# A change to a kernel

A Trainium2 kernel in Tile. Each change is traced through the code before it is run; then its result is given, and at the end why.

## The inputs

From the reference program:

~~~python
D_MODEL = 2048
BATCH = 1
SEQ = 256
DEPTH = 1
HEAD_DIM = 64
BLOCK_Q = 128
SWA_HEADS = 16
SWA_KV_HEADS = 2
SWA_WINDOW = 128
NSA_HEADS = 16
NSA_KV_HEADS = 2
CMP_BLOCK = 32
CMP_STRIDE = 16
CMP_HIDDEN = 256
SEL_BLOCK = 64
SEL_TOPK = 16
SEL_LOCAL = 2
NSA_WINDOW = 512
REL_BUCKETS = 32
REL_MAX_DIST = 4096
REL_HEADS = SWA_HEADS + NSA_HEADS
MEM_LEN = 256
XA_HEADS = 4
XA_HEAD_DIM = 128
D_FF = 4 * D_MODEL
DN_ALPHA = (2.0 * DEPTH) ** 0.25
DN_BETA = (8.0 * DEPTH) ** -0.25
LN_EPS = 1e-5
NEG_INF = -1e30
FORCE_SCORE = 1e4
SPLIT_SIZES = (SWA_HEADS * HEAD_DIM, SWA_KV_HEADS * HEAD_DIM, SWA_KV_HEADS * HEAD_DIM, NSA_HEADS * HEAD_DIM,
               NSA_KV_HEADS * HEAD_DIM, NSA_KV_HEADS * HEAD_DIM, NSA_KV_HEADS * HEAD_DIM,
               NSA_KV_HEADS * HEAD_DIM, NSA_KV_HEADS * HEAD_DIM, NSA_KV_HEADS * HEAD_DIM,
               3 * NSA_HEADS, 2 * D_MODEL)
kernel_name = "hybrid_swa_sink_nsa_gated_deepnorm"
~~~

The reference program's inputs, by name, type and shape:

~~~text
x: float32 [1, 256, 2048]
mem: float32 [1, 256, 2048]
w_in: float32 [1, 2048, 7216]
attn_sinks: float32 [1, 16]
rel_bias_table: float32 [32, 32]
cmp_pos_k: float32 [1, 32, 64]
cmp_w1_k: float32 [1, 2048, 256]
cmp_w2_k: float32 [1, 256, 64]
cmp_pos_v: float32 [1, 32, 64]
cmp_w1_v: float32 [1, 2048, 256]
cmp_w2_v: float32 [1, 256, 64]
w_branch_swa: float32 [1, 1024, 2048]
w_branch_nsa: float32 [1, 1024, 2048]
w_mix_out: float32 [1, 2048, 2048]
ln1_g: float32 [1, 2048]
ln1_b: float32 [1, 2048]
xa_w_q: float32 [1, 2048, 512]
xa_w_kv: float32 [1, 2048, 1024]
xa_w_o: float32 [1, 512, 2048]
ln2_g: float32 [1, 2048]
ln2_b: float32 [1, 2048]
mlp_w1: float32 [1, 2048, 8192]
mlp_w2: float32 [1, 8192, 2048]
ln3_g: float32 [1, 2048]
ln3_b: float32 [1, 2048]
~~~

## The kernel

This version passes the check below. Parts that the changes do not touch are left out, as marked.

~~~python
import math
from contextlib import ExitStack
import numpy as np
import concourse.bass as bass
import concourse.tile as tile
from concourse import mybir
from concourse._compat import with_exitstack
from concourse.masks import make_identity
F32 = mybir.dt.float32
F32R = mybir.dt.float32r
AF = mybir.ActivationFunctionType
OP = mybir.AluOpType
AX = mybir.AxisListType.X
PSUM = bass.MemoryType.PSUM
P = 128
S = 256
D = 2048
KD = D // P
# ... lines 19 to 22 left out
COL_QA, COL_KA, COL_VA, COL_QB = 0, 1024, 1152, 1280
COL_KC, COL_KS = 2304, 2560
COL_GA, COL_GB = 3120, 5168
RAW_BUFS = 5
AHEAD = 3
CMP_AT = 7
CHUNK = 1072
def fp(ap):
    return ap.bitcast(F32)
class Chunk:
    def __init__(self, loads, n, mm, pre=None, with_split=None, post=None, cap=AHEAD, extra=None):
# ... lines 34 to 39 stand in the diff
    def add(self, gen, label):
        self.active.append([gen, label, next(gen)])
    def job(self, gen, label):
        self.jobs.append((gen, label))
    def phase(self, which):
        if which == "pe":
            self.slots += 1
        if which == "pe" and self.jobs and not (self.jobs[0][1] == "nsa" and self.slots % 6 == 0):
            gen, label = self.jobs.pop(0)
            self.add(gen, label)
# ... lines 50 to 56 left out
    def require(self, *labels):
        while any(i[1] in labels for i in self.active) or any(j[1] in labels for j in self.jobs):
            self.phase("ev")
            self.phase("pe")
    def take(self, name):
        while name in self.locks:
            yield "pe"
        self.locks.add(name)
# ... lines 65 to 67 left out
def layer(ctx: ExitStack, tc: tile.TileContext, x, mem, w_in, attn_sinks, rel_bias_table,
          cmp_pos_k, cmp_w1_k, cmp_w2_k, cmp_pos_v, cmp_w1_v, cmp_w2_v, w_branch_swa, w_branch_nsa,
          w_mix_out, ln1_g, ln1_b, xa_w_q, xa_w_kv, xa_w_o, ln2_g, ln2_b, mlp_w1, mlp_w2, ln3_g, ln3_b,
# ... lines 71 to 73 left out
    x, mem, w_in, out = x[0], mem[0], w_in[0], out[0]
    side = Side()
    box = {}
    const = ctx.enter_context(tc.tile_pool(name="const", bufs=1))
    stream = ctx.enter_context(tc.tile_pool(name="stream", bufs=1))
    big = ctx.enter_context(tc.tile_pool(name="big", bufs=1))
    psum = ctx.enter_context(tc.tile_pool(name="psum", bufs=1, space=PSUM))
    def slot(i, shape, dt, name):
        return big.tile(shape, dt, tag=f"T{i}", name=name)
    def bank(tag, name, shape=(P, 512), bufs=None):
        return psum.tile(list(shape), F32, tag=tag, name=name, bufs=bufs or (4 if tag == "acc" else 1))
    idle = const.tile([P, P], F32R, name="idle")
    nc.vector.memset(fp(idle), 0.0)
    def keep_warm(n, tag):
        if n:
            ps = bank(tag, "warm")
# ... lines 90 to 102 left out
    chunks = []
    evac_first = set()
    def two(ap):
        return ap.rearrange("p (a b) -> p a b", a=2)
    state = {"load": 0, "split": 0}
    raws, hs, ls, consumed = {}, {}, {}, set()
    def emit_load():
        c = state["load"]
        raw = stream.tile([P, CHUNK], F32, tag="raw", name="raw", bufs=RAW_BUFS)
        for dst, src in chunks[c].loads:
# ... lines 113 to 163 left out
    def mm_w(acc, xh, xl, h, l, first, last, opens=None, closes=None, cols=None):
# ... lines 165 to 172 left out
    def block_x(w, kt, n0, n, lhs, evac, tags=("acc",) * 4, pre=None, pres=None, with_split=None, rows_last=0, extra=()):
# ... lines 174 to 176 left out
        box = {}
        chunkwise = rows_last < 6
        for k0 in range(0, kt, a_k):
            def mm(h, l, k0=k0):
                if k0 == 0:
                    tiles = [bank(tags[j], "acc") for j in range(2 * nb)]
                    box["acc"] = {(s, b): tiles[s * nb + b][:, :bw] for s in range(2) for b in range(nb)}
                if rows_last and k0 >= kt - rows_last:
                    held = box.setdefault("held", [])
                    held.append((k0, h, l))
                    if chunkwise and k0 < kt - 1:
                        for b in range(nb):
                            mm_rows(held[-1:], 0, b)
                    if k0 == kt - 1:
                        for s in range(2):
                            for b in range(nb):
                                mm_rows(held[-1:] if s == 0 and chunkwise else held, s, b)
                                evac({(s, b): box["acc"][s, b]})
                    return
                for a in range(a_k):
                    k = k0 + a
                    xh, xl = lhs(k)
                    mm_x(box["acc"], lambda s: xh[:, s * P:(s + 1) * P], lambda s: xl[:, s * P:(s + 1) * P],
                         h, l, [(a * n + b * bw, a * n + (b + 1) * bw) for b in range(nb)], k == 0, k == kt - 1)
            def mm_rows(held, s, b):
                a = box["acc"][s, b]
                for k, h, l in held:
# ... lines 204 to 207 left out
                    nc.tensor.matmul(a, lhsT=xl, rhs=h, start=False, stop=k == kt - 1)
            def post():
                evac({(s, b): box["acc"][s, b] for s in range(2) for b in range(nb)})
            if a_k == 1:
                loads = [(lambda r: r[:, :n], row_src(w, k0, n0, n))]
            else:
                loads = [(lambda r: r[:, :1024].rearrange("p (a n) -> p a n", a=a_k),
                          w[k0 * P:(k0 + a_k) * P, n0:n0 + n].rearrange("(a p) n -> p a n", p=P))]
            chunks.append(Chunk(loads, 1024, mm, pre=pres[k0] if pres else pre if k0 == 0 else None,
                                with_split=(lambda k0=k0: with_split(k0, a_k)) if with_split else None,
# ... lines 218 to 223 stand in the diff
        box = {}
        for k0 in range(0, KD, a_k):
            def mm(h, l, k0=k0):
                if k0 == 0:
                    tiles = [bank(tags[j], "acc") for j in range((nt + 1) // 2)]
                    box["t"] = tiles
                    box["acc"] = [tiles[t // 2][:, (t % 2) * S:(t % 2 + 1) * S] for t in range(nt)]
                for a in range(a_k):
                    k = k0 + a
                    xh, xl = rhs(k)
                    mm_w(box["acc"], xh, xl, h[:, a * n:(a + 1) * n], l[:, a * n:(a + 1) * n], k == 0, k == KD - 1)
            def post():
                evac(box["t"])
            if a_k == 1:
                loads = [(lambda r: r[:, :n], row_src(w, k0, n0, n))]
            else:
                loads = [(lambda r: r[:, :1024].rearrange("p (a n) -> p a n", a=a_k),
                          w[k0 * P:(k0 + a_k) * P, n0:n0 + n].rearrange("(a p) n -> p a n", p=P))]
            chunks.append(Chunk(loads, 1024, mm, pre=pre if k0 == 0 else None,
                                post=post if k0 + a_k == KD else None))
    flip = {"n": 0}
    def copy_any(out_, in_, scale=None):
        flip["n"] ^= 1
        if flip["n"]:
            if scale is None:
                nc.scalar.copy(out_, in_)
            else:
                nc.scalar.mul(out_, in_, scale)
        else:
            if scale is None:
                nc.vector.tensor_copy(out_, in_)
            else:
                nc.vector.tensor_scalar(out_, in_, scale, None, op0=OP.mult)
    def hilo(h_ap, l_ap, src, scale=None):
        if scale is None:
            nc.scalar.copy(h_ap, src)
            nc.vector.tensor_sub(l_ap, src, fp(h_ap))
# ... lines 261 to 267 stand in the diff
            ps = bank(tag, "tr")
            for k in range(2):
                for s in range(2):
# ... lines 271 to 285 stand in the diff
    tab = pa.tile([32, 32], F32, name="tab")
    early = slot(3, [P, 4096], F32, "early")
    kraw = early[:, :768].rearrange("p (i s) -> p i s", i=3)
    oneh, umsk, usb = (early[:32, 768 + 384 * i:1152 + 384 * i] for i in range(3))
    posd = [early[:32, 1920 + P * i:2048 + P * i] for i in range(2)]
# ... lines 291 to 294 left out
    post = early[:, 3904:3968].rearrange("p (i c) -> p i c", i=2)
# ... lines 296 to 303 left out
    for i, pos in enumerate((cmp_pos_k, cmp_pos_v)):
# ... lines 305 to 310 left out
    def load_bias(u):
        t = pa.tile([P, 4, S], F32, tag="tbias", name="tbias", bufs=2)
# ... lines 313 to 316 left out
    def small_start():
        for _ in range(4):
            yield "pe"
        yield from side.take("mi")
        ps = bank("mi", "ups")
        nc.tensor.matmul(ps[:32, :384], lhsT=tab, rhs=oneh, start=True, stop=True)
        for i in range(2):
            nc.tensor.transpose(ps[:, 384 + 32 * i:416 + 32 * i], posd[i], ident[:32, :32])
        yield "ev"
        nc.vector.tensor_add(usb, ps[:32, :384], umsk)
        nc.vector.tensor_copy(post, ps[:, 384:448].rearrange("p (i j) -> p i j", i=2))
        side.give("mi")
# ... lines 329 to 339 left out
    blk = slot(2, [P, 2, KD, 32], F32, "blk")
    bst = slot(4, [P, KD, P], F32R, "bst")
# ... lines 342 to 344 left out
    nc.gpsimd.memset(blk, 0.0)
    hid = {}
    kc = pa.tile([P, 2, 2, 16], F32R, name="kc")
    vcs = pa.tile([P, 2, P], F32R, name="vcs")
    bdh = pa.tile([P, 4, P], F32R, name="bdh")
# ... lines 350 to 357 stand in the diff
            return ap.rearrange("p (a n) -> p a n", a=2)
        return [(lambda r: halves(r[:, :1024])[:, :, :P], halves(rows[:, COL_KA:COL_KA + 256])),
                (lambda r: r[:, 128:384], rows[:, COL_KC:COL_KC + 256]),
                (lambda r: halves(r[:, 384:896])[:, :, :P], halves(rows[:, COL_KS:COL_KS + 256])),
                (lambda r: r[:, 944:1072], rows[:, COL_KS + 256:COL_KS + 384]),
                (lambda r: r[:, 768:944], rows[:, COL_KS + 384:COL_KS + 560])]
    cbox = {}
    def stacks():
        for i, (kh, kl, c0) in enumerate(((kah, kal, 0), (ksh, ksl, 0), (ksh, ksl, S))):
            for g in range(2):
                src = kraw[64 * g:64 * g + 64, i, :]
                for half in (g, 1 - g):
                    o = slice(64 * half, 64 * half + 64)
                    nc.scalar.mul(kh[o, g, c0:c0 + S], src, 0.125)
                same = fp(kh[64 * g:64 * g + 64, g, c0:c0 + S])
                for half in (g, 1 - g):
                    o = slice(64 * half, 64 * half + 64)
                    nc.vector.scalar_tensor_tensor(kl[o, g, c0:c0 + S], src, 0.125, same, op0=OP.mult,
                                                   op1=OP.subtract)
                yield "ev"
        nc.vector.tensor_scalar(gt, gt, 1.0, 0.5, op0=OP.add, op1=OP.mult)
    def compress_blocks():
        cps = cbox["c"]
        for i in range(2):
            v = cps[:, i * S:(i + 1) * S].rearrange("p (c j t) -> p t j c", j=8, t=2)
            pv = post[:, i, :].rearrange("p (j t) -> p t j", t=2)
            for g in range(2):
                gr = slice(64 * g, 64 * g + 64)
# ... lines 386 to 410 left out
    def make_c():
        for k in range(KD):
            def mm(h, l, k=k):
                if k == 0:
                    cbox["acc"] = [bank("acc", "acc") for _ in range(4)]
                    cbox["c"] = bank("o", "acc")
                a = cbox["acc"]
                xh, xl = xk(k)
                first, last = k == 0, k == KD - 1
                mm_x({(0, 0): a[0][:, :432], (1, 0): a[1][:, :432]},
                     lambda s: xh[:, s * P:(s + 1) * P], lambda s: xl[:, s * P:(s + 1) * P], h, l, [(512, 944)],
                     first, last)
                outs = [a[2][:, :S], cbox["c"][:, :S], cbox["c"][:, S:], a[2][:, S:], a[3][:, :S]]
                mm_w(outs, xh, xl, h, l, first, last, (0, 1, 4), (2, 3, 4), (0, 128, 256, 384, 944))
            def post():
                a = cbox["acc"]
                evac_c({"x0": a[0][:, :432], "x1": a[1][:, :432], "w0": a[2], "w1": a[3]})
            chunks.append(Chunk(kv_loads(k), 1072, mm, post=post if k == KD - 1 else None))
    def make_cmp():
        def chunk(i, k0):
            def mm(h, l):
                if i == 0 and k0 == 0:
                    hid["ps"] = bank("lg", "hid")
                o = hid["ps"][:, i * S:(i + 1) * S]
                for a in range(4):
                    k = k0 + a
                    for part in (h, l):
                        nc.tensor.matmul(o, lhsT=bst[:, k, :], rhs=part[:, a * S:(a + 1) * S],
                                         start=k == 0 and part is h, stop=k == KD - 1 and part is l)
            w1 = (cmp_w1_k, cmp_w1_v)[i][0]
            return Chunk([(lambda r: r[:, :1024].rearrange("p (a n) -> p a n", a=4),
                           w1[k0 * P:(k0 + 4) * P, :].rearrange("(a p) n -> p a n", p=P))], 1024, mm,
                         pre=lambda: side.require("cblk"),
                         post=(lambda: side.add(compress(), "compress")) if i == 1 and k0 == KD - 4 else None)
        return [chunk(i, k0) for i in range(2) for k0 in range(0, KD, 4)]
    def compress():
# ... lines 447 to 449 left out
        nc.vector.tensor_copy(hs_[:, S:], hid["ps"][:, S:])
        yield "pe"
        yield from side.take("mi")
        ps = [bank("mi", "hidt"), bank("pt", "hidt")]
        for i in range(2):
            r = slice(64 * i, 64 * i + 64)
            for j in range(2):
                nc.tensor.matmul(ps[i][:, 32 * j:32 * j + 32], lhsT=hs_[r, (2 * i + j) * P:(2 * i + j + 1) * P],
                                 rhs=sel[r], start=True, stop=True)
        yield "ev"
        side.give("mi")
        hx, hq = early[:, 2688:2816], early[:, 2816:2944]
        nc.scalar.copy(hx[:, :64], ps[0][:, :64])
        nc.vector.tensor_copy(hx[:, 64:], ps[1][:, :64])
        nc.vector.tensor_mul(hq, hx, hx)
        nc.vector.tensor_scalar(hq, hq, 0.044715, 1.0, op0=OP.mult, op1=OP.add)
        nc.vector.tensor_mul(hq, hq, hx)
        yield "ev"
        nc.scalar.activation(hq, hq, AF.Tanh, scale=GELU_C)
        nc.vector.scalar_tensor_tensor(ht.rearrange("p t c -> p (t c)"), hq[:, :64], 1.0, hx[:, :64], op0=OP.add,
                                       op1=OP.mult)
        nc.vector.scalar_tensor_tensor(hx[:, 64:], hq[:, 64:], 1.0, hx[:, 64:], op0=OP.add, op1=OP.mult)
# ... lines 472 to 474 left out
        yield from side.take("mi")
        ps = bank("mi", "kvc")
        for t in range(2):
            nc.tensor.matmul(ps[:, :32], lhsT=w2k[:, t, :], rhs=ht[:, t, :], start=t == 0, stop=t == 1)
        for g in range(2):
            for t in range(2):
                nc.tensor.matmul(ps[:, 64 + 64 * g:128 + 64 * g],
                                 lhsT=hr[:, t, g].rearrange("p h c -> p (h c)"), rhs=w2v[:, t, :],
                                 start=t == 0, stop=t == 1)
        yield "ev"
# ... lines 485 to 495 stand in the diff
                if (e == 0 and b % 2 == 0) or qs is qs_b:
                    yield "ev"
                src = raw[64 * e:64 * e + 64, 2 * b:2 * b + 2, :]
                h_ap = qs[64 * e:64 * e + 64, 4 * b + e:4 * b + e + 3:2, :]
                l_ap = qs[64 * (1 - e):64 * (1 - e) + 64, 4 * b + e:4 * b + e + 3:2, :]
                nc.scalar.copy(h_ap, src)
                (nc.gpsimd if e else nc.vector).tensor_sub(l_ap, src, fp(h_ap))
    qs_a = qs_b = None
    yt = {}
    class Unit:
        pass
    def unit(u):
        n = Unit()
        n.u, n.nsa, n.g, n.h0 = u, u >= 4, (u % 4) // 2, 4 * (u % 4)
        n.qs = qs_b if n.nsa else qs_a
        n.o = {}
        return n
    def o_bank(n, s):
        n.o[s] = bank(("mi", "o")[s], "o")
        return n.o[s]
    def softmax_job(n, s, qk, regions, order, pv, gate=None, sink=None, first=False, stop=False, done=False, last=False):
        yield "pe"
        lg = bank("lg", "lg")
        for c, w, h, rh, rl in qk:
            o = lg[:, c:c + w]
            if len(rh.shape) == 3:
                o = two(o)
# ... lines 523 to 527 left out
        st = pa.tile([P, 4, 4], F32, tag="st", name="st", bufs=6)
# ... lines 529 to 538 left out
        nc.vector.tensor_scalar(nm, mx, -1.0, None, op0=OP.mult)
# ... lines 540 to 542 left out
        for i, (c, w, h) in enumerate(regions):
# ... lines 544 to 550 left out
        if gate is not None:
            smv = two(sm) if len(gate.shape) == 3 else sm
# ... lines 553 to 556 left out
        pt = bank("pt", "pt")
        for i, b in enumerate(order):
            nc.tensor.transpose(pt[:, i * P:(i + 1) * P], p[:, b * P:(b + 1) * P], ident)
        yield "ev"
        pth = pa.tile([P, 512], F32R, tag="pth", name="pth", bufs=2)
        ptl = pa.tile([P, 512], F32R, tag="ptl", name="ptl", bufs=2)
        hilo(pth, ptl, pt)
        yield "pe"
        o = o_bank(n, s) if first else n.o[s]
        for i, (c, w, v, oc) in enumerate(pv):
            nc.tensor.matmul(o[:, oc:oc + w], lhsT=v, rhs=pth[:, c:c + w], start=first and i == 0, stop=False)
            nc.tensor.matmul(o[:, oc:oc + w], lhsT=v, rhs=ptl[:, c:c + w], start=False, stop=stop and i == len(pv) - 1)
        if done:
            yield "ev"
            name = "b" if n.nsa else "a"
            if name not in yt:
                t = slot(4 + n.nsa, [P, 2, 8, S], F32R, "yt")
                yt[name] = (t[:, 0], t[:, 1])
            yl = pa.tile([64, 512], F32, tag="yl", name="yl", bufs=1)
            y = pa.tile([P, 2, P], F32, tag="y", name="y", bufs=1)
            nc.scalar.copy(yl, o[64:128, :])
            yield "ev0"
            for e in range(2):
                a, b = (t.rearrange("p (k e q) -> p e k q", k=2, e=2)[:, e] for t in (o[0:64, :], yl))
                nc.vector.tensor_add(y[64 * e:64 * e + 64], a, b)
            yield "ev0"
            k0 = 2 * (n.u % 4)
            th, tl = yt[name]
            hilo(th[:, k0:k0 + 2, s * P:(s + 1) * P], tl[:, k0:k0 + 2, s * P:(s + 1) * P], y)
    def swa_unit(u):
        n = unit(u)
        g = n.g
        for hp in range(2):
            hh = (2 * hp, 2 * hp + 1)
            side.job(softmax_job(
                n, 1, [(i * S, S, h, kah[:, g, :], kal[:, g, :]) for i, h in enumerate(hh)],
                [(i * S, S, h) for i, h in enumerate(hh)], (0, 2, 1, 3),
# ... lines 594 to 599 left out
    def cmp_job(n):
        yield "pe"
        g = n.g
        lg = bank("lg", "lgc")
# ... lines 604 to 608 left out
        p = pa.tile([P, 2, 4, 32], F32, tag="pc", name="pc", bufs=2)
# ... lines 610 to 631 left out
        pt = bank("pt", "ptc")
# ... lines 633 to 636 left out
        nc.scalar.copy(ptt[:, :S], pt[:, :S])
        for s in (1, 0):
            yield "ev0"
            for h in range(4):
                r = slice(32 * h, 32 * h + 32)
                hilo(bdh[r, h, :], bdl[r, h, :], ptt[r, s * P:(s + 1) * P])
            yield "pe"
            o = o_bank(n, s)
            for part in (bdh, bdl):
                nc.tensor.matmul(o, lhsT=vcs[:, g, :], rhs=part.rearrange("p h q -> p (h q)"), start=part is bdh,
                                 stop=False)
    def nsa_unit(u):
        n = unit(u)
        g = n.g
        side.job(cmp_job(n), "nsa")
        for b in range(2):
            for hp in range(2):
                hh = (2 * hp, 2 * hp + 1)
                cols = slice(b * S, b * S + S)
                side.job(softmax_job(
                    n, 1, [(i * S, S, h, ksh[:, g, cols], ksl[:, g, cols]) for i, h in enumerate(hh)],
                    [(i * S, S, h) for i, h in enumerate(hh)], (0, 2, 1, 3),
                    [(t * S, S, vs[:, t, 1 + b, g, :], hp * S) for t in range(2)],
                    gate=gt[:, 1].rearrange("p (h j) -> p j h", j=3)[:, 1 + b, n.h0 + 2 * hp:n.h0 + 2 * hp + 2],
                    stop=b == 1 and hp == 1, done=b == 1 and hp == 1), "nsa")
        def rk(t):
            return two(t[:, g, :])[:, :, :P]
        for hp in range(2):
            hh = (2 * hp, 2 * hp + 1)
            side.job(softmax_job(
                n, 0, [(i * S, S, h, rk(ksh), rk(ksl)) for i, h in enumerate(hh)],
                [((2 * i + b) * P, P, h) for i, h in enumerate(hh) for b in range(2)], (0, 2, 1, 3),
                [(b * S, S, vs[:, 0, 1 + b, g, :], hp * S) for b in range(2)],
# ... lines 670 to 676 stand in the diff
            yield from stack_q(qs_a, raw)
            for u in range(4):
# ... lines 679 to 685 stand in the diff
            yield from stack_q(qs_b, raw)
            yield "ev"
            for u in range(4, 8):
# ... lines 689 to 698 stand in the diff
        return box["m"]
    def evac_ga(n0):
        def evac(acc):
            m = merged()
            for (s, b), a in acc.items():
                c = n0 + 512 * b
                nc.scalar.activation(m[:, s, c:c + 512], a, AF.Tanh, scale=0.5)
        return evac
    def evac_ba(n0):
        def evac(acc):
            m = merged()
            for (s, b), a in acc.items():
                c = n0 + 512 * b
                nc.vector.scalar_tensor_tensor(m[:, s, c:c + 512], m[:, s, c:c + 512], 1.0, a, op0=OP.add, op1=OP.mult)
        return evac
    def load_rows(dst, src):
        for c in range(0, D, 512):
            yield "ev"
            nc.sync.dma_start(out=dst[:, :, c:c + 512], in_=src[:, c:c + 512].rearrange("(s p) n -> p s n", p=P))
    def swap_pools():
        side.require("swa", "nsa", "stacks")
        pa_cm.__exit__(None, None, None)
        box["pbcm"] = tc.tile_pool(name="pb", bufs=1, reuse_waits="tile")
        pb = box["pb"] = box["pbcm"].__enter__()
        box["memraw"] = pb.tile([P, 2, D], F32, tag="memraw", name="memraw")
        side.add(load_rows(box["memraw"], mem), "memload")
    def evac_gb(n0):
        def evac(acc):
            for (s, b), a in acc.items():
                t = box["tb", s, b] = box["pb"].tile([P, 512], F32, tag="xptt", name="tb", bufs=4)
                nc.scalar.activation(t, a, AF.Tanh, scale=0.5)
        return evac
    def evac_bb(n0):
        def evac(acc):
            m = merged()
            for (s, b), a in acc.items():
                c = n0 + 512 * b
                t = box["pb"].tile([P, 512], F32, tag="xp", name="gtmp", bufs=3)
# ... lines 737 to 748 stand in the diff
        return lambda k: (yt[name][0][:, k, :], yt[name][1][:, k, :])
    for n0 in (0, 1024):
        block_x(w_in, KD, COL_GA + n0, 1024, xk, evac_ga(n0))
        block_x(w_branch_swa[0], 8, n0, 1024, yk("a"), evac_ba(n0), pre=lambda: side.require("swa"))
        if n0:
            evac_first.add(len(chunks) - 1)
    for n0 in (0, 1024):
# ... lines 756 to 761 stand in the diff
        side.require("mt0")
        pb = box["pb"]
        box["res"] = slot(0, [P, 2, D], F32, "res")
        side.add(load_rows(box["res"], x), "xload")
        box["kt"] = pb.tile([P, 4, S], F32, name="kt")
        box["v"] = pb.tile([P, 2, 512], F32, name="v")
        box["qt"] = pb.tile([P, 4, S], F32, name="qt")
        box["oth"] = pb.tile([P, 4, S], F32R, name="oth")
        box["otl"] = pb.tile([P, 4, S], F32R, name="otl")
        def memt():
# ... lines 772 to 781 stand in the diff
            r = box["res"]
            for (s, b), a in acc.items():
                c = n0 + 512 * b
                nc.vector.scalar_tensor_tensor(r[:, s, c:c + 512], r[:, s, c:c + 512], scale, a, op0=OP.mult,
                                               op1=OP.add)
            if between:
                between(s, c // 512)
            for (s, b), a in acc.items():
                c = n0 + 512 * b
                nc.vector.bn_stats(stats[:, s, c // 512, :], r[:, s, c:c + 512])
            if after:
                after(s, c // 512)
        return evac
    def norm_stats(s, eps):
        nc.vector.bn_aggr(mv[:, s, :], stats[:, s])
        nc.vector.tensor_scalar(mv[:, s, 1:2], mv[:, s, 1:2], eps, None, op0=OP.add)
        nc.gpsimd.tensor_tensor(rstd[:, s, 0:1], mv[:, s, 1:2], mhalf, OP.pow)
    def norm_shift(s):
        nc.vector.scalar_tensor_tensor(rstd[:, s, 1:2], mv[:, s, 0:1], -1.0, rstd[:, s, 0:1], op0=OP.mult, op1=OP.mult)
    def norm_a(s, c0, w, add=None, mul=None):
        v = box["res"][:, s, c0:c0 + w]
        gb = box["gb"]
        nc.scalar.activation(v, v, AF.Identity, scale=rstd[:, s, 0:1], bias=rstd[:, s, 1:2])
        (mul or nc.vector).tensor_mul(v, v, gb[:, 0, c0:c0 + w])
        (add or nc.gpsimd).tensor_add(v, v, gb[:, 1, c0:c0 + w])
    def norm_early(s, c0, w):
        v = box["res"][:, s, c0:c0 + w]
        nc.vector.scalar_tensor_tensor(v, v, mv[:, s, 0:1], box["gb"][:, 0, c0:c0 + w], op0=OP.subtract, op1=OP.mult)
    def norm_late(s, c0, w):
        v = box["res"][:, s, c0:c0 + w]
        nc.vector.scalar_tensor_tensor(v, v, rstd[:, s, 0:1], box["gb"][:, 1, c0:c0 + w], op0=OP.mult, op1=OP.add)
    def norm_t(ss, c0, w, tag):
        ps = bank(tag, "ntr")
        for i, s in enumerate(ss):
            for k in range(w // P):
                nc.tensor.transpose(ps[:, i * w + k * P:i * w + (k + 1) * P], box["res"][:, s, c0 + k * P:c0 + (k + 1) * P],
                                    ident)
        return ps
    def norm_c(ss, c0, w, ps):
# ... lines 821 to 827 stand in the diff
        for j, (ss, c, w) in enumerate(items):
            ps = norm_t(ss, c, w, tags[j % len(tags)])
            yield "ev"
            norm_c(ss, c, w, ps)
            if j + 2 < len(items):
                for s in items[j + 2][0]:
# ... lines 834 to 844 stand in the diff
            norm_shift(s)
        def g():
            yield "ev"
            items = [((s,), 512 * c, 512) for c in range(4) for s in range(2)]
            norm_a(0, 0, 512)
# ... lines 850 to 852 left out
            yield from norm_rest(items, ("lg", "pt"))
        side.add(g(), "ln1")
    def mix_pre():
        side.require("mt1024")
    def mix_half():
        side.require("memt")
        box["gb"] = slot(1, [P, 2, D], F32, "gb1")
        bload(box["gb"][:, 0], ln1_g)
        bload(box["gb"][:, 1], ln1_b)
    block_x(w_mix_out[0], KD, 0, 1024, mk, evac_res(0, 2 * ALPHA), pre=begin_mix)
    evac_first.add(len(chunks) - 1)
# ... lines 864 to 877 stand in the diff
        return evac
    def evac_v(n0):
        def evac(acc):
            for (s, b), a in acc.items():
                nc.scalar.copy(box["v"][:, s, n0:n0 + a.shape[1]], a)
        return evac
    def xa_job(h):
        pb = box["pb"]
        yield "pe"
        lg = bank("lg", "xlg")
        for s in range(2):
            nc.tensor.matmul(lg[:, s * S:(s + 1) * S], lhsT=box["qt"][:, h, s * P:(s + 1) * P], rhs=box["kt"][:, h, :],
                             start=True, stop=True)
        yield "ev"
        st = pb.tile([P, 3, 2], F32, tag="xst", name="xst", bufs=4)
        p = pb.tile([P, 2, S], F32, tag="xp", name="xp", bufs=3)
        nc.vector.reduce_max(st[:, 0], two(lg), axis=AX)
        nc.vector.tensor_scalar(st[:, 1], st[:, 0], -1.0, None, op0=OP.mult)
# ... lines 896 to 899 left out
        for s in range(2):
            nc.vector.tensor_scalar(p[:, s], p[:, s], st[:, 2, s:s + 1], None, op0=OP.mult)
        yield "pe"
        pt = bank("pt", "xpt")
        for s in range(2):
            for m in range(2):
                nc.tensor.transpose(pt[:, (2 * m + s) * P:(2 * m + s + 1) * P], p[:, s, m * P:(m + 1) * P], ident)
        yield "ev"
        ptt = pb.tile([P, 2, S], F32, tag="xptt", name="xptt", bufs=4)
        copy_any(ptt, two(pt))
        if h == 2:
            yield "pe"
            yield "ev"
        yield "pe"
        o = bank("mi" if h == 3 else "o", "xo")
        for m in range(2):
# ... lines 916 to 925 stand in the diff
        bload(box["gb"][:, 0], ln2_g)
        bload(box["gb"][:, 1], ln2_b)
    def after_wo(s, b):
        if b == 3:
# ... lines 930 to 937 stand in the diff
        norm_late(1, 0, 256)
        norm_a(0, 256, 256, mul=nc.gpsimd)
        norm_c((0,), 0, 256, ps)
        ps = norm_t((1,), 0, 256, "pt")
        norm_early(1, 256, 256)
        norm_late(1, 256, 256)
        norm_c((1,), 0, 256, ps)
        norm_shift(1)
        def g():
# ... lines 947 to 951 left out
            yield from norm_rest(items, ("lg", "pt"))
        side.add(g(), "ln2")
        side.phase("ev")
        box["pbcm"].__exit__(None, None, None)
        box["pccm"] = tc.tile_pool(name="pc", bufs=1, reuse_waits="tile")
        box["pc"] = box["pccm"].__enter__()
    def between_wo(s, b):
        if (s, b) == (1, 2):
            norm_shift(0)
            norm_a(0, 0, 256, mul=nc.gpsimd)
    def mlp_tiles(f):
        if f == 0:
            side.require("ln2")
            box["a"] = [slot(1, [P, KD, S], F32, "a0"), slot(3, [P, KD, S], F32, "a1"),
                        slot(5, [P, KD, S], F32, "a2"), box["pc"].tile([P, KD, S], F32, name="a3")]
    def ok(k):
        return box["oth"][:, k, :], box["otl"][:, k, :]
    block_x(xa_w_o[0], 4, 0, 1024, ok, evac_res(0, ALPHA),
            pres=[pre_wo] + [lambda h=h: side.require(f"xa{h}") for h in range(1, 4)])
    def spare(j):
        if j == 0:
            box["spare"] = box["pb"].tile([P, 4, 1024], F32R, tag="memraw", name="spare")
        return box["spare"][:, 2 * j], box["spare"][:, 2 * j + 1]
    block_x(xa_w_o[0], 4, 1024, 1024, ok, evac_res(1024, ALPHA, after_wo, between_wo), rows_last=4,
            extra=[lambda j=j: spare(j) for j in range(2)])
    def evac_a(f):
# ... lines 978 to 991 stand in the diff
            h = box["pc"].tile([P, S], F32R, tag="ah", name="ah", bufs=8)
            l = box["pc"].tile([P, S], F32R, tag="al", name="al", bufs=8)
            src = box["a"][k // KD][:, k % KD, :]
            nc.scalar.copy(h, src)
            nc.vector.tensor_sub(l, src, fp(h))
            ahl[k] = (h, l)
    def load_gb3():
        box["gb"] = slot(2, [P, 2, D], F32, "gb3")
# ... lines 1000 to 1024 left out
    block_x(mlp_w2[0], 64, 0, 1024, lambda k: ahl[k], evac_res(0, ALPHA), with_split=split_a, pre=load_gb3)
    block_x(mlp_w2[0], 64, 1024, 1024, lambda k: ahl[k], evac_res(1024, ALPHA, finish), tags=alt, with_split=split_a,
            rows_last=6, extra=[lambda: [box["pc"].tile([P, 1024], F32R, tag=f"{t}x", name=f"{t}x", bufs=2)
# ... lines 1028 to 1033 left out
    def x_side():
        yield "pe"
        for m in range(1, 8):
            ps = bank("lg" if m % 2 else "pt", "xtr")
            for k in range(2):
                for s in range(2):
# ... lines 1040 to 1048 stand in the diff
    run_chunks()
    box["pccm"].__exit__(None, None, None)
_INS = ["x", "mem", "w_in", "attn_sinks", "rel_bias_table", "cmp_pos_k", "cmp_w1_k", "cmp_w2_k", "cmp_pos_v",
        "cmp_w1_v", "cmp_w2_v", "w_branch_swa", "w_branch_nsa", "w_mix_out", "ln1_g", "ln1_b", "xa_w_q", "xa_w_kv",
        "xa_w_o", "ln2_g", "ln2_b", "mlp_w1", "mlp_w2", "ln3_g", "ln3_b"]
_BUCKET_STARTS = (16, 23, 32, 46, 64, 91, 128, 182)
def _shape_constants():
    dist = np.arange(384) - 127
    onehot = np.zeros((32, 384), np.float32)
    for i, d in enumerate(dist):
        if 0 <= d < S:
            onehot[d if d < 16 else 15 + sum(d >= s for s in _BUCKET_STARTS), i] = 1.0
# ... lines 1061 to 1064 left out
def kernel(**inputs):
    import concourse.bacc as _bacc
    from concourse.bass_utils import run_bass_kernel_spmd as _run
# ... lines 1068 to 1070 left out
    for name, a in inputs.items():
        a = np.ascontiguousarray(a)
        arrays[f"in_{name}_dram"] = a
        args.append(nc.dram_tensor(f"in_{name}_dram", a.shape, mybir.dt.from_np(a.dtype), kind="ExternalInput").ap())
    args.append(nc.dram_tensor("out_0_dram", (1, S, D), F32, kind="ExternalOutput").ap())
# ... lines 1076 to 1079 left out
~~~

## The check

Each version is built for the chip and then run in the instruction-level simulator with its race detector on. The run must end, and the outputs must be finite and agree with the reference within bounds. A version can fail by a data race, a semaphore race, a deadlock, NaN or inf, wrong values, a read of memory that it has not written, or a refusal by the build. The simulator fills memory that was never written with NaN and refuses most reads of bytes that still belong to an earlier tile. Tile gives a tile its slot at its first write; tiles of one tag take their slots in the order in which the code first writes them, while other ready work may be reordered; a deadlock over slots is found when the kernel is built.

## Change 1, to the kernel above

~~~diff
--- before.py
+++ after.py
@@ -34,6 +34,16 @@
         self.loads, self.n, self.mm = loads, n, mm
         self.pre, self.with_split, self.post, self.cap = pre, with_split, post, cap
         self.extra = extra
+class Parts:
+    def __init__(self, *tiles):
+        self.tiles = list(tiles)
+    def part(self, i, k0, k1):
+        return self.tiles[k0 // 8][:, k0 % 8:(k1 - 1) % 8 + 1, i, :]
+    def __call__(self, k):
+        t = self.tiles[k // 8][:, k % 8]
+        return t[:, 0, :], t[:, 1, :]
+    def both(self, k):
+        return self.tiles[k // 8][:, k % 8].rearrange("p i s -> p (i s)")
 class Side:
     def __init__(self):
         self.jobs, self.active, self.locks, self.slots = [], [], set(), 0
@@ -218,6 +228,30 @@
                                 post=post if k0 + a_k == kt and not rows_last else None,
                                 cap=kt - 1 - k0 + len(extra) if k0 >= kt - rows_last else AHEAD,
                                 extra=extra[k0 - kt + rows_last] if 0 <= k0 - kt + rows_last < len(extra) else None))
+    def block_b(w, n0, rhs, evac, tags=("acc",) * 4, pre=None):
+        box = {}
+        for k0 in range(0, KD, 2):
+            def mm(h, l, k0=k0):
+                if k0 == 0:
+                    box["t"] = [bank(tag, "acc") for tag in tags]
+                for a in range(2):
+                    k = k0 + a
+                    for t, o in enumerate(box["t"]):
+                        c = slice((4 * a + t) * P, (4 * a + t + 1) * P)
+                        nc.tensor.matmul(o, lhsT=h[:, c], rhs=rhs.both(k), start=k == 0, stop=False)
+                        nc.tensor.matmul(o[:, :S], lhsT=l[:, c], rhs=rhs(k)[0], start=False, stop=k == KD - 1)
+            def post():
+                evac(box["t"])
+            loads = [(lambda r: r[:, :1024].rearrange("p (a n) -> p a n", a=2),
+                      w[k0 * P:(k0 + 2) * P, n0:n0 + 512].rearrange("(a p) n -> p a n", p=P))]
+            chunks.append(Chunk(loads, 1024, mm, pre=pre if k0 == 0 else None, post=post if k0 + 2 == KD else None))
+    def halves(dst, t, scale=None):
+        if scale is None:
+            nc.scalar.copy(dst, t[:, S:])
+            nc.vector.tensor_add(dst, t[:, :S], dst)
+        else:
+            nc.scalar.mul(dst, t[:, S:], scale)
+            nc.vector.scalar_tensor_tensor(dst, t[:, :S], scale, dst, op0=OP.mult, op1=OP.add)
     def block_w(w, n0, n, rhs, evac, tags=("acc",) * 4, pre=None):
         nt = n // P
         a_k = 1024 // n
@@ -261,7 +295,7 @@
         else:
             nc.scalar.mul(h_ap, src, scale)
             nc.vector.scalar_tensor_tensor(l_ap, src, scale, fp(h_ap), op0=OP.mult, op1=OP.subtract)
-    def transpose_pairs(src, th, tl, pairs, tag):
+    def transpose_pairs(src, parts, pairs, tag):
         for m in pairs:
             if tag == "mi":
                 yield from side.take(tag)
@@ -271,15 +305,16 @@
                     c = (2 * m + k) * P
                     nc.tensor.transpose(ps[:, (2 * k + s) * P:(2 * k + s + 1) * P], src[:, s, c:c + P], ident)
             yield "ev"
-            hilo(th[:, 2 * m:2 * m + 2, :], tl[:, 2 * m:2 * m + 2, :], ps.rearrange("p (k s) -> p k s", k=2))
+            hilo(parts.part(0, 2 * m, 2 * m + 2), parts.part(1, 2 * m, 2 * m + 2), ps.rearrange("p (k s) -> p k s", k=2))
             if tag == "mi":
                 side.give(tag)
             yield "pe"
     pa_cm = tc.tile_pool(name="pa", bufs=1, reuse_waits="tile")
     pa = pa_cm.__enter__()
     xraw = slot(5, [P, 2, D], F32, "xraw")
-    xth = slot(0, [P, KD, S], F32R, "xth")
-    xtl = slot(1, [P, KD, S], F32R, "xtl")
+    def parts_tile(i, name):
+        return slot(i, [P, KD // 2, 2, S], F32R, name)
+    xk = Parts(parts_tile(0, "xt0"), parts_tile(1, "xt1"))
     def load_x(c0, c1, eng=nc.sync):
         eng.dma_start(out=xraw[:, :, c0:c1], in_=x[:, c0:c1].rearrange("(s p) n -> p s n", p=P))
     load_x(0, 256)
@@ -350,8 +385,6 @@
     bdl = pa.tile([P, 4, P], F32R, name="bdl")
     nc.gpsimd.memset(fp(bdh), 0.0)
     nc.gpsimd.memset(fp(bdl), 0.0)
-    def xk(k):
-        return xth[:, k, :], xtl[:, k, :]
     def kv_loads(k):
         rows = w_in[k * P:(k + 1) * P]
         def halves(ap):
@@ -485,11 +518,13 @@
         side.give("mi")
         hilo(kc[:, :, 0, :], kc[:, :, 1, :], two(ps[:, :32]), 0.0625)
         hilo(vcs[:, :, 0:64], vcs[:, :, 64:128], two(ps[:, 64:192]), 0.5)
-    def evac_q(i, tiles):
-        raw = slot(4 + i, [P, 8, S], F32, f"qraw{i}")
+    qraw = {}
+    def evac_q(i, j, tiles):
+        if j == 0:
+            qraw[i] = slot(4 + i, [P, 8, S], F32, f"qraw{i}")
         for b, t in enumerate(tiles):
-            copy_any(raw[:, 2 * b:2 * b + 2, :], two(t))
-        return raw
+            halves(qraw[i][:, 4 * j + b, :], t)
+        return qraw[i]
     def stack_q(qs, raw):
         for b in range(4):
             for e in range(2):
@@ -670,7 +705,7 @@
                 gate=gt[:, 0].rearrange("p (h j) -> p h j", j=3)[:, n.h0 + 2 * hp:n.h0 + 2 * hp + 2, 1:3],
                 stop=hp == 1, done=hp == 1, last=hp == 1), "nsa")
     def evac_qa(tiles):
-        raw = evac_q(0, tiles)
+        raw = evac_q(0, 1, tiles)
         def begin():
             nonlocal qs_a
             qs_a = slot(2, [P, 16, S], F32R, "qs_a")
@@ -679,7 +714,7 @@
                 swa_unit(u)
         side.add(begin(), "swa")
     def evac_qb(tiles):
-        raw = evac_q(1, tiles)
+        raw = evac_q(1, 1, tiles)
         def begin():
             nonlocal qs_b
             qs_b = slot(3, [P, 16, S], F32R, "qs_b")
@@ -689,10 +724,14 @@
                 nsa_unit(u)
         side.add(begin(), "nsa")
     make_c()
-    block_w(w_in, COL_QA, 1024, xk, evac_qa)
+    block_b(w_in, COL_QA, xk, lambda tiles: evac_q(0, 0, tiles))
+    evac_first.add(len(chunks) - 1)
+    block_b(w_in, COL_QA + 512, xk, evac_qa)
     for i, ch in enumerate(make_cmp()):
         chunks.insert(KD + CMP_AT + 1 + 2 * i, ch)
-    block_w(w_in, COL_QB, 1024, xk, evac_qb, pre=lambda: side.require("stacks"))
+    block_b(w_in, COL_QB, xk, lambda tiles: evac_q(1, 0, tiles), pre=lambda: side.require("stacks"))
+    evac_first.add(len(chunks) - 1)
+    block_b(w_in, COL_QB + 512, xk, evac_qb)
     def merged():
         if "m" not in box:
             box["m"] = slot(2, [P, 2, D], F32, "merged")
@@ -737,12 +776,11 @@
                 nc.vector.scalar_tensor_tensor(t, box["tb", s, b], 1.0, a, op0=OP.add, op1=OP.mult)
                 nc.gpsimd.tensor_add(m[:, s, c:c + 512], m[:, s, c:c + 512], t)
             if n0 == 0:
-                box["mth"] = slot(3, [P, KD, S], F32R, "mth")
-                box["mtl"] = slot(4, [P, KD, S], F32R, "mtl")
+                box["mt"] = Parts(parts_tile(3, "mt0"), parts_tile(4, "mt1"))
             def g():
                 for _ in range(3):
                     yield "pe"
-                yield from transpose_pairs(m, box["mth"], box["mtl"], range(n0 // 256, n0 // 256 + 4), "mi")
+                yield from transpose_pairs(m, box["mt"], range(n0 // 256, n0 // 256 + 4), "mi")
             side.add(g(), f"mt{n0}")
         return evac
     def yk(name):
@@ -756,6 +794,7 @@
         block_x(w_in, KD, COL_GB + n0, 1024, xk, evac_gb(n0), pre=swap_pools if n0 == 0 else None)
         block_x(w_branch_nsa[0], 8, n0, 1024, yk("b"), evac_bb(n0))
         evac_first.add(len(chunks) - 1)
+    me, hk = Parts(), Parts()
     def bload(dst, src):
         nc.gpsimd.dma_start(out=dst, in_=src[0:1, :].to_broadcast([P, D]))
     def begin_mix():
@@ -772,10 +811,10 @@
             yield "pe"
             for _ in range(7):
                 yield "pe"
-            box["meth"] = slot(5, [P, KD, S], F32R, "meth")
+            me.tiles.append(parts_tile(5, "met0"))
             side.require("mt1024")
-            box["metl"] = slot(2, [P, KD, S], F32R, "metl")
-            yield from transpose_pairs(box["memraw"], box["meth"], box["metl"], range(8), "mi")
+            me.tiles.append(parts_tile(2, "met1"))
+            yield from transpose_pairs(box["memraw"], me, range(8), "mi")
         side.add(memt(), "memt")
     def evac_res(n0, scale, after=None, between=None):
         def evac(acc):
@@ -821,7 +860,7 @@
         k0, k1 = c0 // P, (c0 + w) // P
         for i, s in enumerate(ss):
             rows = slice(s * P, (s + 1) * P)
-            hilo(box["hth"][:, k0:k1, rows], box["htl"][:, k0:k1, rows],
+            hilo(hk.part(0, k0, k1)[:, :, rows], hk.part(1, k0, k1)[:, :, rows],
                  ps[:, i * w:(i + 1) * w].rearrange("p (k s) -> p k s", s=P))
     def norm_rest(items, tags):
         yield "pe"
@@ -834,11 +873,10 @@
                     norm_a(s, *items[j + 2][1:])
             yield "pe"
     def mk(k):
-        return box["mth"][:, k, :], box["mtl"][:, k, :]
+        return box["mt"](k)
     def after_mix(s, b):
         side.require("memt")
-        box["hth"] = slot(3, [P, KD, S], F32R, "h1th")
-        box["htl"] = slot(4, [P, KD, S], F32R, "h1tl")
+        hk.tiles = [parts_tile(3, "h1t0"), parts_tile(4, "h1t1")]
         for s in range(2):
             norm_stats(s, 4 * EPS)
         for s in range(2):
@@ -864,14 +902,10 @@
     chunks[-8].pre = mix_pre
     block_x(w_mix_out[0], KD, 1024, 1024, mk, evac_res(1024, 2 * ALPHA, after_mix), tags=("lg", "pt", "o", "mi"),
             pre=mix_half)
-    def mek(k):
-        return box["meth"][:, k, :], box["metl"][:, k, :]
-    def hk(k):
-        return box["hth"][:, k, :], box["htl"][:, k, :]
     def evac_t(name, scale):
         def evac(tiles):
             for b, t in enumerate(tiles):
-                copy_any(box[name][:, 2 * b:2 * b + 2, :], two(t), scale)
+                halves(box[name][:, b, :], t, scale)
             if name == "qt":
                 for h in range(4):
                     side.job(xa_job(h), f"xa{h}")
@@ -916,10 +950,11 @@
             nc.tensor.matmul(o[:, :S], lhsT=box["v"][:, m, h * P:(h + 1) * P], rhs=ptt[:, m, :], start=m == 0, stop=m == 1)
         yield "ev"
         hilo(box["oth"][:, h, :], box["otl"][:, h, :], o[:, :S])
-    block_w(xa_w_kv[0], 0, 512, mek, evac_t("kt", None))
-    block_x(xa_w_kv[0], KD, 512, 256, mek, evac_v(0))
-    block_w(xa_w_q[0], 0, 512, hk, evac_t("qt", 128 ** -0.5), pre=lambda: side.require("ln1"))
-    block_x(xa_w_kv[0], KD, 768, 256, mek, evac_v(256))
+    block_b(xa_w_kv[0], 0, me, evac_t("kt", None))
+    evac_first.add(len(chunks) - 1)
+    block_x(xa_w_kv[0], KD, 512, 256, me, evac_v(0))
+    block_b(xa_w_q[0], 0, hk, evac_t("qt", 128 ** -0.5), pre=lambda: side.require("ln1"))
+    block_x(xa_w_kv[0], KD, 768, 256, me, evac_v(256))
     def pre_wo():
         side.require("xa0")
         box["gb"] = slot(1, [P, 2, D], F32, "gb2")
@@ -930,8 +965,7 @@
             norm_stats(s, EPS)
         if (s, b) != (1, 3):
             return
-        box["hth"] = slot(2, [P, KD, S], F32R, "h2th")
-        box["htl"] = slot(4, [P, KD, S], F32R, "h2tl")
+        hk.tiles = [parts_tile(2, "h2t0"), parts_tile(4, "h2t1")]
         keep_warm(20, "mi")
         norm_early(1, 0, 256)
         ps = norm_t((0,), 0, 256, "lg")
@@ -978,14 +1012,23 @@
         def evac(tiles):
             mlp_tiles(f)
             for b, t in enumerate(tiles):
-                r = box["pc"].tile([P, 512], F32, tag="relu", name="relu", bufs=4)
+                r = box["pc"].tile([P, 512], F32, tag="relu", name="relu", bufs=2)
                 nc.scalar.activation(r, t, AF.Relu)
                 k = 8 * f + 2 * b
                 nc.gpsimd.tensor_mul(box["a"][k // KD][:, k % KD:k % KD + 2, :], two(r), two(r))
         return evac
+    def evac_b(f):
+        def evac(tiles):
+            for b, t in enumerate(tiles):
+                r = box["pc"].tile([P, S], F32, tag="sum", name="sum", bufs=4)
+                halves(r, t)
+                k = 4 * f + b
+                nc.vector.scalar_tensor_tensor(box["a"][k // KD][:, k % KD, :], r, 0.0, r, op0=OP.max, op1=OP.mult)
+        return evac
     alt = ("lg", "pt", "o", "mi")
-    for f in range(8):
-        block_w(mlp_w1[0], 1024 * f, 1024, hk, evac_a(f), tags=alt if f % 2 else ("acc",) * 4)
+    block_w(mlp_w1[0], 0, 1024, hk, evac_a(0))
+    for f in range(2, 16):
+        block_b(mlp_w1[0], 512 * f, hk, evac_b(f), tags=("acc",) * 4 if f % 2 else alt)
     ahl = {}
     def split_a(k0, n):
         for k in range(k0, k0 + n):
@@ -1040,9 +1083,9 @@
                     c = (2 * m + k) * P
                     nc.tensor.transpose(ps[:, (2 * k + s) * P:(2 * k + s + 1) * P], xraw[:, s, c:c + P], ident)
             yield "ev"
-            hilo(xth[:, 2 * m:2 * m + 2, :], xtl[:, 2 * m:2 * m + 2, :], ps.rearrange("p (k s) -> p k s", k=2))
+            hilo(xk.part(0, 2 * m, 2 * m + 2), xk.part(1, 2 * m, 2 * m + 2), ps.rearrange("p (k s) -> p k s", k=2))
             yield "pe"
-    for g in transpose_pairs(xraw, xth, xtl, range(1), "pt"):
+    for g in transpose_pairs(xraw, xk, range(1), "pt"):
         pass
     side.add(x_side(), "x")
     side.add(small_start(), "small")
~~~

### Trace

1. The diff in order.
- `Parts`: accessor over two tiles `[P, 8, 2, S]`; `part`, `__call__`, `both`.
- `block_b`: 8 chunks of two k rows by 512 columns, four banks from `tags`, matmuls into `o` and `o[:, :S]`.
- `halves(dst, t, scale)`: ScalarE copy of columns 256..511, then a VectorE add of columns 0..255.
- `transpose_pairs`, `xk`, `x_side`: tiles T0 and T1 become `xt0`, `xt1`.
- `evac_q(i, j, tiles)`: `qraw{i}` on tag T4 or T5, allocated at `j == 0`.
- QA and QB: each one `block_w` becomes two `block_b`, and `evac_first` gains indices.
- `mt`, `me`, `hk`: the same T tags, now split by k instead of by hi/lo.
- `evac_t`, the first `xa_w_kv` block and the `xa_w_q` block: `block_b`.
- MLP: `relu` bufs 4 to 2, new tag `sum` with bufs 4, f = 0 by `block_w`, f = 2..15 by `block_b`.

2. `Parts` arithmetic. `parts_tile` is 8*2*256*4 = 16384 bytes per partition, equal to the old 16*256*4. For pair m = 0, `part(0, 0, 2)` gives tile 0, rows 0:2. For m = 3, k 6..8 gives `6:(7 % 8)+1` = 6:8 of tile 0. For m = 4, tile 1, rows 0:2; for m = 7, tile 1, rows 6:8. `norm_c` with w = 512 at c0 = 512c covers k 4c..4c+4, which does not straddle 8; at w = 256 with c0 = 0 it covers 0:2. The remaining ln2 items are in lines left out. `both(k)` is hi then lo, 512 contiguous columns. The indices agree.

3. `block_b` accumulation. Does the second matmul lose or double anything? At k = 0, a = 0 the first matmul writes all 512 columns with `start=True`, covering one 2 KiB bank, so the bits of the bank are cleared and then set on every column. The second, with `start=False`, adds `l` times hi into columns 0..255. Later k have start False on both. At k = 15 only columns 0..255 get `stop=True`. Could columns 256..511 suffer from never being stopped? The Trainium skill's PSUM page states that `last_mm` behaves as 0x0, so the data are complete. The result is hi*hi + lo*hi in the left half and hi*lo in the right half; `halves` adds them. The column slices `(4a + t)*128` end at 1024, matching the load `"(a p) n -> p a n"` with n = 512. The values are right.

4. `halves` operands. `nc.vector.tensor_add(dst, t[:, :S], dst)` has one PSUM input and one SBUF input; the same holds for the `scalar_tensor_tensor`. Do ScalarE and VectorE read the one bank together? The VectorE instruction reads `dst`, which the ScalarE instruction writes, so Tile orders the two. The inner `halves(ap)` of `kv_loads` is local and only shadows. Closed.

5. Chunk positions around QA. `make_c` appends chunks 0..15. The old QA had n = 1024, so `a_k = 1` and 16 chunks, 16..31 before insertion. `chunks.insert(KD + CMP_AT + 1 + 2 * i, ch)` puts compression chunks at 24, 26, ..., 38. The old last QA chunk thus sat at 39, after all eight compression chunks, and its `post` was the first write to `qraw0`. The new QA first half has chunks 16..23, with `evac_first` holding 23 and `post` at that chunk. The second half then lies at 25, 27, ..., 37, 39, between the compression chunks.

6. Who holds T4 at the end of chunk 23? `bst = slot(4, [P, KD, P], F32R, "bst")` is tag T4 in pool `big`, one slot. Its readers are the compression chunks: `nc.tensor.matmul(o, lhsT=bst[:, k, :], ...)` at 24, 26, ..., 38. `evac_q(0, 0, tiles)` makes `qraw[0] = slot(4 + 0, ...)`, also T4, and `halves` writes it. Is `bst` finished by then? No: its first matmul reader is chunk 24 and its last is chunk 38. So the first write to `qraw0` waits for the release of `bst`, which depends on all its accessors, the matmuls of chunk 38 included.

7. Does waiting there do harm, or does `qraw0` simply fill later? The evacuation of chunk 23 must free the four `acc` banks. `bank("acc", ...)` gives tag acc 4 bufs, and both QA halves use the default `tags=("acc",) * 4`, four banks each. Chunk 25, first of the second half, takes four new `acc` tiles, which need all four banks of the first half. Those are released only after `halves` has read them into `qraw0`. The chain is:
- chunk 25's matmuls wait for `halves` of chunk 23;
- `halves` waits for T4, hence for chunk 38;
- chunk 38 stands after 25, 27, ..., 37.

8. Can the later compression matmuls be moved ahead of chunk 25? They write `hid` in bank lg, not acc, so PSUM alone would allow it. Their weights come through the stream: `raw` has 5 bufs, and the split tiles are first written in chunk order. Second-half chunks 25, 27, 29, 31, 33, 35 and 37 cannot run their matmuls, so their split tiles stay held: seven pairs must be kept before chunk 38 can be split. The split depth is in lines left out, but `cap` defaults to AHEAD = 3. On that printed default the look-ahead of the stream is far below seven held chunks. The cycle then stays closed.

9. The other ordering: might `compress_blocks` write `bst` only after `qraw0` is written? `pre=lambda: side.require("cblk")` runs it at the latest before chunk 24, and chunk 23's evacuation could come first. Then `bst` would wait for `qraw0`, whose readers are in `stack_q`, started by `evac_qa` after chunk 39. Chunk 24 needs `bst` earlier, and its split tiles block the stream in the same way. Both orders of first write make a cycle.

10. Remaining places.
- QB: `qraw1` takes T5, where `xraw` has been transposed long before; no compression chunk is interleaved there.
- `me`: `met1` on T2 follows `side.require("mt1024")`.
- `h2t0` on T2 follows the kv chunks that read `met1`.
- MLP: tags `relu` 2*2 KiB and `sum` 4*1 KiB equal the old 4*2 KiB.
- f = 1 of the old loop (columns 1024..2047) is covered by the new f = 2, 3, and k = 4f + b starts at 8, ending at 63.

These close.

11. Forecast. The arithmetic of the hi/lo packing holds and no unordered access was found. The first fault to be met is the slot cycle on T4: `qraw0` is first written half-way through QA while `bst` is still needed by eight interleaved compression chunks, and the `acc` banks tie the two together. It does not depend on data or timing; the only doubt is the unprinted split depth. The build should report the deadlock over slots.

Verdict before the run: it deadlocks (chance of passing: 7 in 100).

### Result

The version deadlocked.

~~~text
DeadlockException: Deadlock detected!
Tile raw_971 (needed by I-972, InstDMACopy from kernel.py::123) is waiting for a slot of tag 'raw' (without tag= or offset=, a tile's tag is its name) of pool 'stream' (bufs=5); all of that tag's slots are held by raw_813, raw_843, raw_873, raw_901, raw_924.
Tile qraw0_958 (needed by I-959, InstTensorCopy from kernel.py::250) is waiting for a slot of tag 'T4' of pool 'big' (bufs=1); all of that tag's slots are held by bst_119.
Tile acc_994 (needed by I-998, InstMatmult from kernel.py::241) is waiting for a slot of tag 'acc' (without tag= or offset=, a tile's tag is its name) of pool 'psum' (bufs=4); all of that tag's slots are held by acc_753, acc_754, acc_755, acc_756.
If the tiles on a line above must be live at the same time, raise bufs= for their tag or give some of them another tag.
  line 1119, in kernel: with tile.TileContext(nc) as tc:
~~~

## Trying a fix

Steps 6 to 8 found this cycle: qraw0_958 waits for T4, held by bst_119; acc_994 waits for acc_753 to acc_756; raw_972 waits behind five held raws. A repair must give qraw0 a free slot: T5, with qraw1 and both yt tiles exchanged to match.

~~~diff
--- before.py
+++ after.py
@@ -522,5 +522,5 @@
     def evac_q(i, j, tiles):
         if j == 0:
-            qraw[i] = slot(4 + i, [P, 8, S], F32, f"qraw{i}")
+            qraw[i] = slot(5 - i, [P, 8, S], F32, f"qraw{i}")
         for b, t in enumerate(tiles):
             halves(qraw[i][:, 4 * j + b, :], t)
@@ -606,5 +606,5 @@
             name = "b" if n.nsa else "a"
             if name not in yt:
-                t = slot(4 + n.nsa, [P, 2, 8, S], F32R, "yt")
+                t = slot(5 - n.nsa, [P, 2, 8, S], F32R, "yt")
                 yt[name] = (t[:, 0], t[:, 1])
             yl = pa.tile([64, 512], F32, tag="yl", name="yl", bufs=1)
~~~

T5 holds only `xraw`, whose transposes end before `make_c` does, so chunk 23 can be evacuated. `qraw1` follows `bst` after chunk 38, and each yt tile still follows its own qraw. The new point is `mt1` behind the NSA yt on T4: its first write comes with pairs 4 to 7, after the last `w_branch_nsa` block. `met0` on T5 follows the SWA yt. No space is added. Left-out users of T5 and a hidden second fault remain the risk. Chance of passing: 80 in 100.

The patched version passed the check.

The run confirms that T5 is free for `qraw0` and that no slot cycle remains; the patched version was not run on a chip. The patch cures the fault and gives up no part of the change. The two lines passed together, so neither is proven alone. "`raw_972` waits" is false: the tile is `raw_971`, and 972 numbers the instruction. "A repair must give qraw0 a free slot" is too strict: giving `bst` a slot of its own, where space allows, would also break this cycle, and was not tried. "T5 holds only `xraw`" rested in part on left-out lines, as the try says when it names left-out users of T5 as a risk.

## Why change 1 failed

The rule is the check's: a tile gets its slot at its first write, and a tag with one buffer has one holder until that holder's last use. In the kernel before the change, one `block_w` covered all of QA, and its only evacuation came after chunk 39. `qraw0` was therefore first written when the last reader of `bst`, chunk 38, already stood ahead of it.

On a chip. The build stops while the instructions are being ordered, so no program exists and nothing reaches a chip.

The trace in hindsight. The forecast was right. Steps 5 to 7 decided it and hold: the chunk positions, `bst` on T4, and the `acc` banks behind chunk 25. Step 8 rested on left-out lines for the split depth and on the printed `AHEAD = 3`; the message confirms a stalled stream, but names the five `raw` slots and not the split tiles that the step counts. Step 9 left open which tile reaches T4 first; the message settles it, since `bst` is the holder. The reverse order was not run. The trace named no second fault, none showed, and the patched version keeps the packing of steps 2 to 4.

To carry over. When an evacuation is moved earlier among interleaved chunks, check whether the single-slot tag of its destination is still held by a tile that later chunks read, and whether those chunks wait for anything this evacuation frees, directly or, as here, by standing in the stream behind chunks that do.
